# A change to a kernel

A Trainium2 kernel in Tile. Each change is traced through the code before it is run; then its result is given, and at the end why.

## The inputs

From the reference program:

~~~python
D_MODEL = 1024
BATCH = 1
SEQ = 1024
DEPTH = 1
D_PLE = 256
RWKV_WIDTH = D_MODEL // 2
HEAD_SIZE = 64
N_HEADS = RWKV_WIDTH // HEAD_SIZE
POOL_WIDTH = D_MODEL - RWKV_WIDTH
POOL_WINDOWS = (2, 4, 8, 16)
N_POOL_GROUPS = len(POOL_WINDOWS)
POOL_GROUP = POOL_WIDTH // N_POOL_GROUPS
DECAY_LORA = 64
AAA_LORA = 64
GATE_LORA = 128
RWKV_SPLITS = (RWKV_WIDTH, 2 * RWKV_WIDTH, 3 * RWKV_WIDTH, 3 * RWKV_WIDTH + DECAY_LORA, 3 * RWKV_WIDTH + DECAY_LORA + AAA_LORA)
RWKV_IN = 3 * RWKV_WIDTH + DECAY_LORA + AAA_LORA + GATE_LORA
IN_WIDTH = RWKV_IN + POOL_WIDTH
D_FF = -(-8 * D_MODEL // (3 * 256)) * 256
ALPHA = (2.0 * DEPTH) ** 0.25
BETA = (8.0 * DEPTH) ** -0.25
LN_EPS = 1e-5
GN_EPS = 1e-5 * HEAD_SIZE
kernel_name = 'hybrid_rwkv7_pool_deepnorm'
_drawn_inputs = setup_inputs
def setup_inputs(seed: int = 0) -> dict:
    key = jax.random.key(seed)
    ks = jax.random.split(key, 32)
    f32 = jnp.float32
    L, D = DEPTH, D_MODEL
    def nrm(k, shape, scale):
        return jax.random.normal(k, shape, f32) * scale
    lin = jnp.linspace(0.0, 1.0, RWKV_WIDTH, dtype=f32)
    return {
        'x': nrm(ks[0], (BATCH, SEQ, D), 1.0),
        'p': nrm(ks[1], (L, BATCH, SEQ, D_PLE), 1.0),
        'ln_in_g': 1.0 + nrm(ks[2], (D,), 0.02),
        'ln_in_b': nrm(ks[3], (D,), 0.02),
        'w_in': nrm(ks[4], (L, D, IN_WIDTH), D ** -0.5),
        'mu_shift': jax.random.uniform(ks[5], (L, RWKV_IN), f32),
        'w0': (-6.0 + 5.0 * lin ** 0.85)[None, :] + nrm(ks[6], (L, RWKV_WIDTH), 0.1),
        'wl_up': nrm(ks[7], (L, DECAY_LORA, RWKV_WIDTH), 0.1 * DECAY_LORA ** -0.5),
        'a0': nrm(ks[8], (L, RWKV_WIDTH), 0.1),
        'al_up': nrm(ks[9], (L, AAA_LORA, RWKV_WIDTH), 0.1 * AAA_LORA ** -0.5),
        'gl_up': nrm(ks[10], (L, GATE_LORA, RWKV_WIDTH), GATE_LORA ** -0.5),
        'k_k': 0.85 + nrm(ks[11], (L, RWKV_WIDTH), 0.05),
        'k_a': 1.0 + nrm(ks[12], (L, RWKV_WIDTH), 0.05),
        'r_k': nrm(ks[13], (L, N_HEADS, HEAD_SIZE), 0.1),
        'lnx_g': 1.0 + nrm(ks[14], (L, RWKV_WIDTH), 0.02),
        'lnx_b': nrm(ks[15], (L, RWKV_WIDTH), 0.02),
        'pool_w': nrm(ks[16], (L, N_POOL_GROUPS, POOL_GROUP, POOL_GROUP), POOL_GROUP ** -0.5),
        'pool_scale': 1.0 + nrm(ks[17], (L, POOL_WIDTH), 0.1),
        'w_out': nrm(ks[18], (L, D, D), BETA * D ** -0.5),
        'ln1_g': 1.0 + nrm(ks[19], (L, D), 0.02),
        'ln1_b': nrm(ks[20], (L, D), 0.02),
        'ffn_gate': nrm(ks[21], (L, D, D_FF), D ** -0.5),
        'ffn_up': nrm(ks[22], (L, D, D_FF), D ** -0.5),
        'ffn_down': nrm(ks[23], (L, D_FF, D), BETA * D_FF ** -0.5),
        'pl_proj': nrm(ks[24], (L, D_PLE, D), BETA * D_PLE ** -0.5),
        'pl_gate': nrm(ks[25], (L, D, D), D ** -0.5),
        'ln2_g': 1.0 + nrm(ks[26], (L, D), 0.02),
        'ln2_b': nrm(ks[27], (L, D), 0.02),
    }
def setup_inputs(seed=0):
    import zlib
    import numpy as np
    out = dict(_drawn_inputs(seed))
    spreads = {}
    factors = {'ln_in_b': 2.889,
     'wl_up': 8.0,
     'a0': 7.12,
     'al_up': 7.602,
     'k_k': 8.0,
     'k_a': 6.015,
     'lnx_g': 22.424,
     'lnx_b': 22.735,
     'ln1_g': 2.8,
     'ln1_b': 2.901,
     'ln2_g': 7.852,
     'ln2_b': 8.736,
     'pool_scale': 2.856}
    for name, (base, spread) in spreads.items():
        noise = np.random.default_rng([zlib.crc32(name.encode()), seed]).standard_normal(out[name].shape)
        drawn = base * np.exp(spread * noise) if base else spread * noise
        out[name] = __import__('jax').numpy.asarray(drawn.astype(out[name].dtype))
    for name, factor in factors.items():
        out[name] = (out[name] * factor).astype(out[name].dtype)
    return out
~~~

## The kernel

This version passes the check below. Parts that the changes do not touch are left out, as marked.

~~~python
import math
from contextlib import ExitStack
import concourse.bass as bass
import concourse.tile as tile
from concourse import mybir
from concourse._compat import with_exitstack
from concourse.masks import make_identity
F32 = mybir.dt.float32
F32R = mybir.dt.float32r
AF = mybir.ActivationFunctionType
ALU = mybir.AluOpType
PSUM = bass.MemoryType.PSUM
DRAM = bass.MemoryType.DRAM
AX = mybir.AxisListType
T = 1024
OUT_K = [4, 5, 6, 7, 0, 1, 2, 3]
D = 1024
KT = 8
NP = 4
CH = 64
NC = 8
NFF = 22
PLE = 256
ALPHA = 2.0 ** 0.25
LN_EPS = 1e-5
GN_EPS = 1e-5 * 64
DECAY = [7.38403150e-01, -2.23932079e-01, 3.39554149e-02, -3.43247040e-03,
         2.60245296e-04, -1.58445669e-05, 7.95516283e-07]
MU, W0, A0, KK, KA, RK, LG, LB, PS, IG, IB, MG, MB = 0, 14, 18, 22, 26, 30, 34, 38, 42, 46, 54, 62, 70
NCOL = 78
def _no(*_):
    pass
@with_exitstack
def hybrid_layer(ctx, tc, x, pT, w_in, cols, rows, lora, gl, pool_w, w_out,
                 ff_gate, ff_up, ff_down, pl_proj, pl_gate, out, dbg=_no):
    nc = tc.nc
    V, S, G, PE = nc.vector, nc.scalar, nc.gpsimd, nc.tensor
    def mm(o, l, r, a, z):
        PE.matmul(o, lhsT=l, rhs=r, start=a, stop=z)
    def mul(o, a, b):
        V.tensor_tensor(o, a, b, ALU.mult)
    cp = ctx.enter_context(tc.tile_pool(name="const", bufs=1))
    dp = ctx.enter_context(tc.tile_pool(name="scr", bufs=2, space=DRAM))
    hp = ctx.enter_context(tc.tile_pool(name="act", bufs=4))
    pa = ExitStack()
    cq = pa.enter_context(tc.tile_pool(name="const2", bufs=1))
    ident = cp.tile([128, 128], F32, name="ident")
    make_identity(nc, ident)
    bones = cq.tile([128, 128], F32, name="bones")
# ... lines 50 to 52 left out
    jm = cq.tile([128, 128], F32, name="jm")
    V.tensor_scalar(jm, bones, 1.0 / 64, None, ALU.mult)
    cmat = cq.tile([128, 128], F32, name="cmat")
    V.tensor_tensor(cmat, ident, jm, ALU.subtract)
    gmask = cq.tile([128, 128], F32, name="gmask")
    bmask = cq.tile([128, 4], F32, name="bmask")
# ... lines 59 to 70 left out
    e0 = cq.tile([128, 65 * NC + 1], F32, name="e0")
    V.memset(e0, 0.0)
    V.memset(e0[:, 0:65 * NC + 1:65], 1.0)
    cnt = cq.tile([128, 16], F32, name="cnt")
    for j in range(16):
        V.memset(cnt[:, j:j + 1], 1.0 / (j + 1))
    epsl = cp.tile([128, 1], F32, name="epsl")
    V.memset(epsl, LN_EPS)
    epsg = cq.tile([128, 1], F32, name="epsg")
    V.memset(epsg, GN_EPS)
    qb = cq.tile([128, 2], F32, name="qb")
    V.memset(qb[:, 0:1], DECAY[5])
    V.memset(qb[:, 1:2], DECAY[0])
    col = cp.tile([128, NCOL], F32, name="col")
    nc.scalar.dma_start(col, cols)
    omu = cq.tile([128, 14], F32, name="omu")
    V.tensor_scalar(omu, col[:, MU:MU + 14], -1.0, 1.0, ALU.mult, ALU.add)
    nbias = cp.tile([128, 16], F32, name="nbias")
    V.tensor_scalar(nbias[:, 0:8], col[:, IB:IB + 8], -1.0, None, ALU.mult)
    V.tensor_scalar(nbias[:, 8:16], col[:, MB:MB + 8], -1.0, None, ALU.mult)
    hw0 = cq.tile([128, 8], F32, name="hw0")
    V.tensor_scalar(hw0, col[:, W0:W0 + 8], 0.5, None, ALU.mult)
    hka = cq.tile([128, 4], F32, name="hka")
    V.tensor_scalar(hka, col[:, KA:KA + 4], 0.5, None, ALU.mult)
    oka = cq.tile([128, 4], F32, name="oka")
    V.tensor_scalar(oka, col[:, KA:KA + 4], -0.5, 1.0, ALU.mult, ALU.add)
    lor = cq.tile([128, 512], F32, name="lor")
    glw = cq.tile([128, 512], F32, name="glw")
    h_d = dp.tile([T, D], F32, name="h_d", bufs=1)
    ya_d = dp.tile([NP, 128, T], F32, name="ya_d", bufs=1)
    yb_d = dp.tile([NP, 128, T], F32, name="yb_d", bufs=1)
    e_d = dp.tile([T, D], F32, name="e_d", bufs=1)
    pe_d = dp.tile([T, D], F32, name="pe_d", bufs=1)
    m_d = dp.tile([T, D], F32, name="m_d", bufs=1)
    a_d = dp.tile([7, NFF // 2, 128, 512], F32, name="a_d", bufs=1)
    rkv_d = dp.tile([3 * NP, 128, 512], F32, name="rkv_d", bufs=1)
    st8 = cq.tile([128, NP, 64], F32, name="st8")
    mmp = ctx.enter_context(tc.tile_pool(name="mm", bufs=3, space=PSUM))
    def act_tiles(nm):
        return [hp.tile([128, KT, 512], F32R, name=f"{nm}{i}", tag="act") for i in range(4)]
    hT = act_tiles("hT")
    def stats(pool, srcs):
        n = len(srcs)
        mv = pool.tile([128, 4, 2], F32, name="mv", tag="mv", bufs=2)
        for j, src in enumerate(srcs):
            st = pool.tile([128, 2, 6], F32, name="st", tag="st", bufs=2)
            for i in range(2):
                V.bn_stats(st[:, i, :], src[:, 512 * i:512 * i + 512])
            V.bn_aggr(mv[:, j, :], st.rearrange("p a b -> p (a b)"))
        var = mv[:, 0:n, 1]
        rs = pool.tile([128, 4], F32, name="rs", tag="rs", bufs=2)[:, 0:n]
        S.activation(rs, var, AF.Abs_reciprocal_sqrt, bias=epsl)
        sd = pool.tile([128, 4], F32, name="sd", tag="sd", bufs=2)[:, 0:n]
        V.scalar_tensor_tensor(sd, var, LN_EPS, rs, ALU.add, ALU.mult)
        V.scalar_tensor_tensor(sd, sd, -0.5, rs, ALU.mult, ALU.mult)
        V.scalar_tensor_tensor(rs, sd, 1.5, rs, ALU.add, ALU.mult)
        return [mv[:, j, 0:1] for j in range(n)], [rs[:, j:j + 1] for j in range(n)]
    def center(pool, xh, on_act):
        m, rs = stats(pool, xh)
        nm = pool.tile([128, 4], F32, name="nm", tag="nm", bufs=2)
        for j, xt in enumerate(xh):
            if j not in on_act:
                V.tensor_scalar(xt, xt, m[j], rs[j], ALU.subtract, ALU.mult)
                continue
            V.scalar_tensor_tensor(nm[:, j:j + 1], m[j], -1.0, rs[j], ALU.mult, ALU.mult)
            S.activation(xt, xt, AF.Identity, bias=nm[:, j:j + 1], scale=rs[j])
    def flip(xh, hl, g, b, tmp, lo):
        for k in range(KT):
            pt = mmp.tile([128, 512], F32, name="pt", tag="mm")
            for i in range(4):
                PE.transpose(pt[:, 128 * i:128 * i + 128], xh[i][:, 128 * k:128 * k + 128], ident)
            gc, bc = col[:, g + k:g + k + 1], col[:, b + k:b + k + 1]
            h, l = hl[0][k], hl[1][k]
            S.activation(h, pt, AF.Identity, bias=bc, scale=gc)
            hb = tmp()
            nb = 0 if g == IG else 8
            S.activation(hb, h.bitcast(F32), AF.Identity, bias=nbias[:, nb + k:nb + k + 1])
            (lo[k % 2]).scalar_tensor_tensor(l, pt, gc, hb, ALU.mult, ALU.subtract)
    with pa:
        s1 = pa.enter_context(tc.tile_pool(name="a1", bufs=2))
        s2 = pa.enter_context(tc.tile_pool(name="a2", bufs=2))
        zpool = ExitStack()
        s3 = zpool.enter_context(tc.tile_pool(name="a3", bufs=2, side="right"))
        pap = pa.enter_context(tc.tile_pool(name="pa", bufs=1, space=PSUM))
        pbp = pa.enter_context(tc.tile_pool(name="pb", bufs=2, space=PSUM))
        chp = pa.enter_context(tc.tile_pool(name="chp", bufs=1, space=PSUM))
        yp = pa.enter_context(tc.tile_pool(name="yp", bufs=1, space=PSUM))
        def psa(name):
            return pap.tile([128, 512], F32, name=name, tag="pa")
        def psb(name):
            return pbp.tile([128, 512], F32, name=name, tag="pb")
        KA_BUFS = 6
        def k2(name, dt=F32, w=512):
            return s1.tile([128, w], dt, name=name, tag="k2", bufs=KA_BUFS)
        def kb(name):
            return s1.tile([128, NC, 64], F32, name=name, tag="kb", bufs=3)
        rga = s1.tile([128, D], F32, name="rga", tag="bk", bufs=2)
        rba = s1.tile([128, D], F32, name="rba", tag="bk", bufs=2)
        xs = []
        def load_x(hf):
            for i in range(4):
                tt = 4 * hf + i
                if i % 2 == 0:
                    tag, n = (("ga", 2), ("ga", 2), ("gB", 1), ("gK", 1))[2 * hf + i // 2]
                    xt2 = s2.tile([128, 2, D], F32, name=f"x{tt}", tag=tag, bufs=n)
                xt = xt2[:, i % 2, :]
                nc.sync.dma_start(xt, x[128 * tt:128 * tt + 128, :])
                xs.append(xt)
        def norm_x(hf):
            center(s1, xs[4 * hf:4 * hf + 4], ())
            flip(xs[4 * hf:4 * hf + 4], [[t[:, k, :] for k in range(KT)] for t in hT[2 * hf:2 * hf + 2]], IG, IB, lambda: k2("ht"), (V, V))
        def keep_x(hf):
            for i in range(4):
                tt = 4 * hf + i
                E = V
                E.tensor_tensor(xs[tt], xs[tt], rga, ALU.mult)
                E.tensor_tensor(xs[tt], xs[tt], rba, ALU.add)
                nc.sync.dma_start(h_d[128 * tt:128 * tt + 128, :], xs[tt])
        def z_weights(j, pre=None):
            hs, ls = [], []
            pool, th, nh, tl, nl = pre or (s3, "wh", 2, "wl", 2)
            for q in range(2):
                wr = s3.tile([128, 4, 128], F32, name="wr", tag="wr", bufs=2)
                nc.sync.dma_start(wr, w_in[j, :, 4 * q:4 * q + 4, :])
                wh = pool.tile([128, 4, 128], F32R, name="wh", tag=th, bufs=nh)
                S.copy(wh, wr)
                wl = pool.tile([128, 4, 128], F32R, name="wl", tag=tl, bufs=nl)
                V.tensor_tensor(wl, wr, wh.bitcast(F32), ALU.subtract)
                hs.append(wh)
                ls.append(wl)
            return hs, ls
        def z_part(pz, w, q, hf):
            hs, ls = w
            hh, hl = hT[2 * hf], hT[2 * hf + 1]
            for i in range(4):
                k = 4 * q + i
                mm(pz, hs[q][:, i, :], hh[:, k, :], k == 0, False)
                mm(pz, hs[q][:, i, :], hl[:, k, :], False, False)
                mm(pz, ls[q][:, i, :], hh[:, k, :], False, k == KT - 1)
        def z_mm(j):
            w = z_weights(j)
            pz = [mmp.tile([128, 512], F32, name=f"pz{hf}", tag="mm") for hf in range(2)]
            for q in range(2):
                for hf in range(2):
                    z_part(pz[hf], w, q, hf)
            return pz
        def z_shift(j, dst, pz=None):
            pz = pz or z_mm(j)
            mu, om = col[:, MU + j:MU + j + 1], omu[:, j:j + 1]
            zc = s1.tile([128, 1], F32, name="zc", tag="zc", bufs=2)
            for hf in range(2):
# ... lines 222 to 225 left out
                if hf == 0:
                    S.copy(zc, pz[hf][:, 511:512])
                else:
                    V.scalar_tensor_tensor(d[:, 0:1], zc, mu, d[:, 0:1], ALU.mult, ALU.add)
        cut = [slice(0, 512), slice(512, 1024)]
        class Proj:
            def part(self, src, cs, h, l):
                r = kb("er").rearrange("p c t -> p (c t)")
                nc.sync.dma_start(r, src[:, cs])
                S.copy(h, r)
                V.tensor_tensor(l, r, h.bitcast(F32), ALU.subtract)
                return h, l
            def tokens(self, hf):
                t = s2.tile([128, 4, 512], F32R, name="eq", tag="kt", bufs=1)
                return [self.part(pT[128 * k:128 * k + 128], cut[hf], t[:, 2 * k, :], t[:, 2 * k + 1, :]) for k in range(2)]
            def weights(self, cf):
                res = []
                for k in range(2):
                    h, l = [s1.tile([128, 512], F32R, name="ew", tag=tag, bufs=n)
                            for tag, n in (("rkv", 6), ("rkv", 6)) if cf] or                            [s1.tile([128, 512], F32R, name="ew", tag=tag, bufs=2) for tag in ("ex", "fx")]
                    res.append(self.part(pl_proj[128 * k:128 * k + 128], cut[cf], h, l))
                return res
            def out(self, q, w, hf, cf):
                for i in range(4):
                    tsl = slice(128 * i, 128 * i + 128)
                    ps = psb("pe") if i % 2 else yp.tile([128, 512], F32, name="pe", tag="py")
                    for k in range(2):
                        mm(ps, q[k][0][:, tsl], w[k][0], k == 0, False)
                        mm(ps, q[k][0][:, tsl], w[k][1], False, False)
                        mm(ps, q[k][1][:, tsl], w[k][0], False, k == 1)
                    o = s2.tile([128, 512], F32, name="eo", tag="post", bufs=2)
                    S.copy(o, ps)
                    t0 = 512 * hf + 128 * i
                    nc.sync.dma_start(pe_d[t0:t0 + 128, cut[cf]], o)
            def begin(self):
                self.q, self.w0 = self.tokens(0), self.weights(0)
                self.out(self.q, self.w0, 0, 0)
            def rest(self):
                w1 = self.weights(1)
                self.out(self.q, w1, 0, 1)
                q = self.tokens(1)
                self.out(q, w1, 1, 1)
                self.out(q, self.w0, 1, 0)
        halves = lambda t: [t[:, 0:512], t[:, 512:1024]]
        lw = s1.tile([128, T], F32, name="lw", bufs=1)
        gs = s1.tile([128, T], F32, name="gs", bufs=1)
# ... lines 272 to 278 left out
        for hf in range(2):
            norm_x(hf)
            zp.append([mmp.tile([128, 512], F32, name="pz12", tag="mm"), psb("pz13")])
# ... lines 282 to 299 left out
        HR = [slice(0, 64), slice(64, 128)]
        def front(pair, q, p, s, r, k, v):
# ... lines 302 to 323 left out
            Ep = s2.tile([128, NC, 65], F32, name="Ep", tag="ep", bufs=1)
# ... lines 325 to 329 left out
            gi = s1.tile([128, NC, 1], F32, name="gi", tag="gi", bufs=2)
            V.reciprocal(gi, Ep[:, :, 64:65])
            ge = s1.tile([128, NC, 1], F32, name="ge", tag="ge", bufs=4)
# ... lines 333 to 349 left out
            bk = s1.tile([128, NC, 128], F32, name="bk", tag="bk", bufs=2)
# ... lines 351 to 359 left out
            bv = s2.tile([128, 512], F32, name="bv", tag="bv", bufs=4)
            V.tensor_tensor(bv, pb, v, ALU.mult)
            vt = s2.tile([128, NC, 64], F32, name="vt", tag="vt", bufs=4)
# ... lines 363 to 368 left out
        def gram(pr):
            gmb = gmask[:, None, :].to_broadcast([128, 4, 128])
            gx = [s2.tile([128, 2, NC, 128], F32, name=n, tag=n, bufs=1) for n in ("gB", "gK")]
            kt2 = s2.tile([128, 2, NC, 128], F32, name="kt", tag="kt", bufs=1)
# ... lines 373 to 393 left out
        def inverse(pr):
            gB = pr["gB"]
            abf = s1.tile([128, 272], F32, name="ab", tag="ab", bufs=1)
            ab = abf[:, 0:256].rearrange("b (s t) -> b s t", t=16)
            QR = HR
            for q in range(2):
# ... lines 400 to 403 left out
                dc = s1.tile([128, NC, 16], F32, name="dc", tag="dc", bufs=2)
                V.tensor_reduce(dc, dg.rearrange("p c (q t) -> p c t q", q=4), AX.X, ALU.add)
                d1 = dp.tile([NC, 128, 16], F32, name="d1", tag="d1", bufs=4)
# ... lines 407 to 409 left out
            eff = s1.tile([128, 528], F32, name="ef", tag="ef", bufs=1)
# ... lines 411 to 416 left out
            tm = s1.tile([128, 512], F32, name="tm", tag="kb", bufs=3)
            for t in range(1, 4):
# ... lines 419 to 421 left out
                V.tensor_reduce(e4[:, :, 0:t, t:t + 1], tv, AX.X, ALU.add)
            def off(lo, n):
                mi, hi = lo + n, lo + 2 * n
                tv = tm[:, 0:n * n * n].rearrange("b (i t s) -> b i t s", t=n, s=n)
# ... lines 426 to 439 left out
            EF = []
            for q in range(2):
                d2 = dp.tile([2 * NC, 128, 16], F32, name="d2", tag="d2", bufs=4)
                nc.sync.dma_start(d2.rearrange("(x c) (a i) t -> (c a) x (i t)", x=2, i=16), ef[QR[q]])
                cc = s1.tile([128, 2 * NC, 16], F32, name="cc", tag="cc", bufs=2)
                nc.sync.dma_start(cc, d2.rearrange("g p t -> p g t"))
                E_, F_ = [s1.tile([128, NC, 64], F32, name=n, tag=n, bufs=2) for n in ("ex", "fx")]
# ... lines 447 to 451 left out
            def diag(l, rr, nm):
                ps = psb(nm)
                for c in range(NC):
                    for R in HR:
                        mm(ps[R, 64 * c:64 * c + 64], l[R, c, :], rr[R, c, :], True, True)
                return v3(ps)
# ... lines 458 to 460 left out
            for i in range(3):
                for q, (E_, n1) in enumerate(EF):
                    pz = diag(n1, rr[q], "pzz")
                    if i != 1:
                        rr[q] = kb("rr") if i == 0 else gB[:, q, :, 0:64]
                    V.tensor_tensor(rr[q], pz, E_, ALU.add)
        def chain(pr):
# ... lines 468 to 470 left out
            vt = [d["vt"] for d in tk2]
            st = [[st8[:, p, :] if s else None for p in ps_]]
            st += [[ga[:, q, c, 0:64] for q in range(2)] for c in range(NC - 1)] + [[st8[:, p, :] for p in ps_]]
            def small(nm, *parts):
                ps = chp.tile([128, 2, 64], F32, name=nm, tag="ch")
                for q in range(2):
                    for i, (l, rr) in enumerate(parts):
                        for R in HR:
                            mm(ps[R, q, :], l[q][R, :], rr[q][R, :], i == 0, i == len(parts) - 1)
                return ps
            two = lambda t, c, o: [t[:, q, c, o:o + 64] for q in range(2)]
            for c in range(NC):
                more = c + 1 < NC or s == 0
                sc = st[c]
                vc = [v[:, c, :] for v in vt]
                parts = [(two(gK, c, 0), vc)]
                if sc[0] is not None:
                    parts.append((two(ga, c, 0), sc))
                ws = s2.tile([128, 2, 64], F32, name="ws", tag="ws", bufs=2)
                V.tensor_copy(ws, small("cw", *parts))
                if more and sc[0] is not None:
                    sg = s2.tile([128, 2, 64], F32, name="sge", tag="sge", bufs=2)
                    for q in range(2):
                        S.activation(sg[:, q, :], sc[q], AF.Copy, scale=tk2[q]["ge"][:, c, :])
                pu = small("cu", (two(gB, c, 0), [ws[:, q, :] for q in range(2)]))
                V.tensor_copy(gB[:, :, c, 0:64], pu)
                if more:
                    pn = small("cs", (two(kt, c, 64), vc), (two(kt, c, 0), two(gB, c, 0)))
                    for q in range(2):
                        if sc[0] is None:
                            V.tensor_scalar(st[c + 1][q], pn[:, q, :], tk2[q]["ge"][:, c, :], None, ALU.mult)
                        else:
                            V.scalar_tensor_tensor(st[c + 1][q], pn[:, q, :], tk2[q]["ge"][:, c, :], sg[:, q, :],
                                                   ALU.mult, ALU.add)
            for q, d in enumerate(tk2):
                py = yp.tile([128, 512], F32, name="py", tag="py") if q == 0 else psb("py")
                for c in range(NC):
                    parts = [(vt[q][:, c, :], gK[:, q, c, 64:128]), (gB[:, q, c, 0:64], gB[:, q, c, 64:128])]
                    if st[c][q] is not None:
                        parts.append((st[c][q], ga[:, q, c, 64:128]))
                    for i, (l, rr) in enumerate(parts):
                        for R in HR:
                            mm(py[R, 64 * c:64 * c + 64], l[R, :], rr[R, :], i == 0, i == len(parts) - 1)
                post(d, py)
        def post(d, py):
            p, s = d["p"], d["s"]
            pt = lambda n: s2.tile([128, 512], F32, name=n, tag="post", bufs=2)
            ys = pt("ys")
            S.activation(ys, py, AF.Square)
            pvv = chp.tile([128, 512], F32, name="pvv", tag="ch")
            mm(pvv, jm, ys, True, True)
            y0 = pt("y0")
            S.activation(y0, pvv, AF.Abs_reciprocal_sqrt, bias=epsg)
            V.scalar_tensor_tensor(ys, pvv, GN_EPS, y0, ALU.add, ALU.mult)
            V.scalar_tensor_tensor(ys, ys, -0.5, y0, ALU.mult, ALU.mult)
# ... lines 526 to 528 left out
            pg = chp.tile([128, 512], F32, name="pgate", tag="ch")
            mm(pg, glw[:, 128 * p:128 * p + 128], gs[:, 512 * s:512 * s + 512], True, True)
            V.scalar_tensor_tensor(ys, ys, col[:, LB + p:LB + p + 1], pg, ALU.add, ALU.mult)
            nc.sync.dma_start(ya_d[p, :, 512 * s:512 * s + 512], ys)
            dbg(f"ya{p}{s}", ys)
        def rkv(b, p, s):
            return s1.tile([128, 512], F32, name="rkv"[b] + f"{p}{s}", tag="rkv", bufs=6)
        def z_pair(p):
            res = []
            for b in range(3):
                t = [rkv(b, p, 0), s3.tile([128, 512], F32, name="rkv"[b] + f"{p}1", tag="pg", bufs=5)]
                z_shift(4 * b + p, t)
                nc.sync.dma_start(rkv_d[3 * p + b], t[1])
                res.append(t[0])
            return res
        def z_again(p):
            res = []
            for b in range(3):
                t = rkv(b, p, 1)
                nc.sync.dma_start(t, rkv_d[3 * p + b])
                res.append(t)
            return res
        def pool_group(g):
            W = 2 << g
            def pk2(n, w=512):
                return s3.tile([128, w], F32, name=n, tag="pg", bufs=5)
            pz = z_mm(14 + g)
            res = []
            plw = s3.tile([128, 128], F32, name="plw", tag="plw", bufs=1)
            nc.sync.dma_start(plw, pool_w[:, g, :])
            uh = []
            for hf in range(2):
                u = pk2("u", w=528)
                if hf == 0:
                    G.memset(u[:, 0:16], 0.0)
                else:
                    G.tensor_copy(u[:, 0:16], uh[0][:, 512:528])
                S.copy(u[:, 16:528], pz[hf])
                uh.append(u)
            for hf in range(2):
                u = uh[hf]
                a = pk2("wsa", w=528)
                b = pk2("wsb", w=528) if W > 2 else None
                ex = W - 2
                V.tensor_tensor(a[:, 16 - ex:528], u[:, 16 - ex:528], u[:, 15 - ex:527], ALU.add)
# ... lines 574 to 580 left out
                dd = a[:, 16:528]
                n = W - 1 if hf == 0 else 0
                V.scalar_tensor_tensor(dd[:, n:], dd[:, n:], 1.0 / W, us[:, n:], ALU.mult, ALU.subtract)
                if n:
                    V.tensor_tensor(dd[:, 0:n], dd[:, 0:n], cnt[:, 0:n], ALU.mult)
                    V.tensor_tensor(dd[:, 0:n], dd[:, 0:n], us[:, 0:n], ALU.subtract)
                res.append(dd)
            return plw, res
        def pool_out(g, plw, res):
            for hf, dd in enumerate(res):
                py = mmp.tile([128, 512], F32, name="pp", tag="mm")
                mm(py, plw, dd, True, True)
                S.activation(dd, py, AF.Copy, scale=col[:, PS + g:PS + g + 1])
                nc.sync.dma_start(yb_d[g, :, 512 * hf:512 * hf + 512], dd)
                dbg(f"yb{g}{hf}", dd)
        tk = []
        def fr(t):
            s, p = divmod(t, 4)
            if t % 2 == 0:
                tk.append(dict(t=[], ga=s2.tile([128, 2, NC, 128], F32, name="ga", tag="ga", bufs=2)))
            v = z_pair(p) if s == 0 else z_again(p)
            if t < 2:
                keep_x(t)
            front(tk[-1], t % 2, p, s, *v)
        def solve(pr):
            with tc.high_priority():
                gram(pr)
                inverse(pr)
                chain(pr)
# ... lines 610 to 617 left out
        for g in (2, 1, 0):
            pools.append(pool_group(g))
            pool_out(g + 1, *pools[-2])
        pool_out(0, *pools[-1])
        zpool.close()
        ostk = ExitStack()
        s4 = ostk.enter_context(tc.tile_pool(name="a4", bufs=2, side="right"))
        wo = act_tiles("wo")
        def wo_part(i, cf):
            return [wo[i // 2][:, 4 * (i % 2) + 2 * x + cf, :] for x in range(2)]
        def out_weights():
            for i in range(8):
                k = OUT_K[i]
                for cf in range(2):
                    h, l = wo_part(i, cf)
                    r = s4.tile([128, 512], F32, name="wr4", tag="o", bufs=2)
                    nc.sync.dma_start(r, w_out[128 * k:128 * k + 128, 512 * cf:512 * cf + 512])
                    S.copy(h, r)
                    V.tensor_tensor(l, r, h.bitcast(F32), ALU.subtract)
        def mix(tt):
            tsl = slice(128 * tt, 128 * tt + 128)
            n = 8 if tt < 4 else 6
            yh, yl = [], []
            for g in range(2):
                m = (4, n - 4)[g]
                yr = s4.tile([128, 4, 128], F32, name="mr", tag="mr", bufs=1)[:, 0:m, :]
                h = s4.tile([128, 4, 128], F32R, name="mh", tag="mh", bufs=4)[:, 0:m, :]
                l = s4.tile([128, 4, 128], F32R, name="ml", tag="ml", bufs=4)[:, 0:m, :]
                nc.sync.dma_start(yr, (yb_d, ya_d)[g][0:m, :, tsl].rearrange("k p t -> p k t"))
                S.copy(h, yr)
                V.tensor_tensor(l, yr, h.bitcast(F32), ALU.subtract)
                yh += [h[:, i, :] for i in range(m)]
                yl += [l[:, i, :] for i in range(m)]
            for cf in range(2):
                cs = slice(512 * cf, 512 * cf + 512)
                o = s4.tile([128, 512], F32, name="o", tag="o", bufs=2)
                nc.sync.dma_start(o, h_d[tsl, cs])
                ps = mmp.tile([128, 512], F32, name="pm", tag="mm")
                for i in range(n):
                    wh, wl = wo_part(i, cf)
                    mm(ps, yh[i], wh, i == 0, False)
                    mm(ps, yh[i], wl, False, False)
                    mm(ps, yl[i], wh, False, i == n - 1)
                V.tensor_tensor(o, ps, o, ALU.add)
                nc.sync.dma_start(m_d[tsl, cs], o)
        out_weights()
        for tt in range(4):
            mix(tt)
    sp = ctx.enter_context(tc.tile_pool(name="b", bufs=2, reuse_waits="tile"))
    dnp = ctx.enter_context(tc.tile_pool(name="dnb", bufs=5, space=PSUM, reuse_waits="tile"))
    acc = [sp.tile([128, D], F32, name=f"acc{tt}", tag="acc", bufs=8) for tt in range(8)]
    def load_acc(tt):
        nc.sync.dma_start(acc[tt], m_d[128 * tt:128 * tt + 128, :])
    for tt in range(4):
        load_acc(tt)
    center(sp, acc[0:4], range(4))
    for tt in range(4, 8):
        mix(tt)
    ostk.close()
    bstk = ExitStack()
    bp = bstk.enter_context(tc.tile_pool(name="bp", bufs=1, side="right", reuse_waits="tile"))
    NB = {"raw": 6, "g": 4, "pu": 4, "w": 8, "a": 4}
    def small(tag, nm, dt=F32):
        return sp.tile([128, 512], dt, name=nm, tag=tag, bufs=NB[tag])
    def wide(tag, nm, dt=F32R):
        return sp.tile([128, 2, 512], dt, name=nm, tag=tag, bufs=NB[tag])
    def flat(t):
        return t.rearrange("p x c -> p (x c)")
    def big(nm):
        return bp.tile([128, KT, 512], F32R, name=nm, tag="big", bufs=3)
    def split(h, l, r):
        S.copy(h, r)
        V.tensor_tensor(l, r, h.bitcast(F32), ALU.subtract)
        return h, l
    def load(src, nm):
        r = small("raw", nm)
        nc.sync.dma_start(r.rearrange("p (k c) -> p k c", c=src.shape[2]) if len(src.shape) == 3 else r, src)
        return r
    def wsplit(r, nm):
        t = wide("w", nm)
        return split(t[:, 0, :], t[:, 1, :], r)
    b12, b11, b21, b22 = act_tiles("h1")
    h1b = [[b11, b21], [b12, b22]]
    h1p = [[[h1b[hf][k // 4][:, 4 * x + k % 4, :] for k in range(KT)] for x in range(2)]
           for hf in range(2)]
    def norm(hf):
        flip(acc[4 * hf:4 * hf + 4], h1p[hf], MG, MB, lambda: small("raw", "ht1"), (V, V))
    def brow(i, nm, tag):
        t = flat(wide(tag, nm, F32))
        nc.sync.dma_start(t, rows[i:i + 1, :].to_broadcast([128, D]))
        return t
    norm(0)
    for tt in range(4, 8):
        load_acc(tt)
    def gate_weights(cf, n):
        wg = []
        t = big("wgb") if cf else None
        for k in range(KT):
            r = load(pl_gate[128 * k:128 * k + 128, 512 * cf:512 * cf + 512], "wgr")
            if k < n:
                wg.append(wsplit(r, "wg"))
            elif cf and k >= 4:
                wg.append(split(t[:, 2 * k - 8, :], t[:, 2 * k - 7, :], r))
            else:
                wg.append(split(small("g", "wgh", F32R), small("pu", "wgl", F32R), r))
        return wg
    wg0 = gate_weights(0, 4)
    t23 = big("w23")
    w23 = []
    for i, k in enumerate((2, 3)):
        hl = [t23[:, 4 * i + 2 * x:4 * i + 2 * x + 2, :].rearrange("p c f -> p (c f)") for x in range(2)]
        for cf in range(2):
            r = load(w_out[128 * k:128 * k + 128, 512 * cf:512 * cf + 512], "w23r")
            split(hl[0][:, 512 * cf:512 * cf + 512], hl[1][:, 512 * cf:512 * cf + 512], r)
        w23.append(hl)
    yh, yl = flat(wide("a", "y23h")), flat(wide("a", "y23l"))
    for i in range(2):
        r = load(ya_d[2 + i, :, 512:1024], "y23")
        split(yh[:, 512 * i:512 * i + 512], yl[:, 512 * i:512 * i + 512], r)
    for tt in range(4, 8):
        for cf in range(2):
            cs = slice(512 * cf, 512 * cf + 512)
            ps = mmp.tile([128, 512], F32, name="pm", tag="mm")
            for i, (wh, wl) in enumerate(w23):
                tsl = slice(512 * i + 128 * tt - 512, 512 * i + 128 * tt - 384)
                mm(ps, yh[:, tsl], wh[:, cs], i == 0, False)
                mm(ps, yh[:, tsl], wl[:, cs], False, False)
                mm(ps, yl[:, tsl], wh[:, cs], False, i == 1)
            V.tensor_tensor(acc[tt][:, cs], ps, acc[tt][:, cs], ALU.add)
    wg1 = gate_weights(1, 4)
    center(sp, acc[4:8], range(4))
    norm(1)
    def embed(wg, cf, hf, also=None):
        cs = slice(512 * cf, 512 * cf + 512)
        for tt in range(4 * hf, 4 * hf + 4):
            tsl = slice(128 * tt, 128 * tt + 128)
            hsl = slice(128 * (tt % 4), 128 * (tt % 4) + 128)
            hh, hl = h1p[hf]
            pa2 = wide("a", "per", F32)
            pe, sg = pa2[:, 0, :], pa2[:, 1, :]
            nc.sync.dma_start(pe, pe_d[tsl, cs])
            ps = dnp.tile([128, 512], F32, name="pgt", tag="dn")
            for k in range(KT):
                wh, wl = wg[k]
                mm(ps, hh[k][:, hsl], wh, k == 0, False)
                mm(ps, hh[k][:, hsl], wl, False, False)
                mm(ps, hl[k][:, hsl], wh, False, k == KT - 1)
            S.activation(sg, ps, AF.Sigmoid)
            V.tensor_tensor(sg, pe, sg, ALU.mult)
            nc.sync.dma_start(e_d[tsl, cs], sg)
            if also is not None:
                also(tt % 4)
    def parts(t, k):
        return t[:, k, :].bitcast(F32), t[:, 4 + k, :].bitcast(F32)
    def keep(t, k, r):
        split(t[:, k, :], t[:, 4 + k, :], r)
    def sums13(k):
        (h11, l11), (h12, l12), (h22, l22) = [parts(t, k) for t in (b11, b12, b22)]
        t1, t3 = [small("raw", f"t{i}") for i in range(2)]
        V.tensor_tensor(t3, h22, h12, ALU.subtract)
        V.tensor_tensor(t3, t3, l12, ALU.subtract)
        V.tensor_tensor(t3, t3, l22, ALU.add)
        keep(tb3, k, t3)
        V.tensor_tensor(t1, h12, h11, ALU.subtract)
        V.tensor_tensor(t1, t1, l11, ALU.subtract)
        V.tensor_tensor(t1, t1, l12, ALU.add)
        keep(tb1, k, t1)
    def less(k, dst, b, t):
        (hb, lb), (ht, lt) = parts(b, k), parts(t, k)
        r = small("raw", "tr")
        V.tensor_tensor(r, hb, ht, ALU.subtract)
        V.tensor_tensor(r, r, lt, ALU.subtract)
        V.tensor_tensor(r, r, lb, ALU.add)
        keep(dst, k, r)
    embed(wg0, 0, 0)
    embed(wg1, 1, 0)
    tb1, tb3 = big("tb1"), big("tb3")
    wg2 = gate_weights(0, 4)
    embed(wg1, 1, 1, sums13)
    tb2 = big("tb2")
    embed(wg2, 0, 1, lambda k: less(k, tb2, b22, tb1))
    tb4 = hp.tile([128, KT, 512], F32R, name="tb4", tag="act")
    for k in range(4):
        less(k, tb4, b21, tb2)
    def seven(src, f, ps_, evict):
        a = [[load(src[f + i, :, 4 * j:4 * j + 4, :], f"a{i}{j}") for j in range(2)] for i in range(2)]
        (a11, a12), (a21, a22) = a
        w1, w2 = wsplit(a11, "p1"), wsplit(a12, "p2")
        s3 = small("raw", "s3")
        V.tensor_tensor(s3, a11, a21, ALU.subtract)
        V.tensor_tensor(a21, a21, a22, ALU.add)
        V.tensor_tensor(a11, a21, a11, ALU.subtract)
        w6, w5 = wsplit(a11, "p6"), wsplit(a21, "p5")
        V.tensor_tensor(a12, a12, a11, ALU.subtract)
        w7, w3, w4 = wsplit(s3, "p7"), wsplit(a12, "p3"), wsplit(a22, "p4")
        def prod(w, b, nm):
            ps = ps_(nm)
            for k in range(4):
                ks = slice(128 * k, 128 * k + 128)
                mm(ps, w[0][:, ks], b[:, k, :], k == 0, False)
                mm(ps, w[0][:, ks], b[:, 4 + k, :], False, False)
                mm(ps, w[1][:, ks], b[:, k, :], False, k == 3)
            return ps
        def add(ps, u, t):
            V.tensor_tensor(t, ps, u, ALU.add)
            return t
# ... lines 824 to 833 left out
    def gate_up(n, mid):
        f = 2 * n
        g = {}
        def keep_gate(i, t, ps, u, c):
            d = g[i, t] = small("g", "gs")
            V.tensor_tensor(d, ps, u, ALU.add)
            S.activation(d, d, AF.Silu)
        def save(i, t):
            nc.sync.dma_start(a_d[i, n], t)
        def keep_up(i, t, ps, u, c):
            d = g[i, t]
            c = small("pu", "c") if c is None else c
            V.tensor_tensor(c, ps, u, ALU.add)
            V.tensor_tensor(d, c, d, ALU.mult)
            if (i, t) != (0, 1):
                save({(0, 0): 0, (1, 0): 1, (1, 1): 3}[i, t], d)
        seven(ff_gate, f, lambda nm: mmp.tile([128, 512], F32, name=nm, tag="mm"), keep_gate)
        mid()
        seven(ff_up, f, lambda nm: dnp.tile([128, 512], F32, name=nm, tag="dn"), keep_up)
# ... lines 853 to 863 left out
    def fin(tt):
        a = acc[tt]
        (m,), (rs,) = stats(sp, [a])
        V.scalar_tensor_tensor(a, a, m, grows[0], ALU.subtract, ALU.mult)
        V.scalar_tensor_tensor(a, a, rs, grows[1], ALU.mult, ALU.add)
        nc.sync.dma_start(out[128 * tt:128 * tt + 128, :], a)
# ... lines 870 to 872 left out
        for cf in range(2):
# ... lines 874 to 884 left out
    NK = NFF // 2
    bstk.close()
    bq = ctx.enter_context(tc.tile_pool(name="bq", bufs=1, side="right", reuse_waits="tile"))
    px = [mmp.tile([128, 512], F32, name="px", tag="mm") for i in range(3)]
    px.append(dnp.tile([128, 512], F32, name="px", tag="dn"))
    py = [dnp.tile([128, 512], F32, name="py", tag="dn") for i in range(4)]
    t4 = bq.tile([128, NK, 512], F32, name="t4", tag="t4", bufs=1)
    def parts_of_two():
        while True:
            for _ in range(8):
                yield wide("w", "dw")
            for _ in range(4):
                t = hp.tile([128, KT, 512], F32R, name="da", tag="act")
                for i in range(4):
                    yield t[:, 2 * i:2 * i + 2, :]
            for _ in range(6):
                yield bq.tile([128, 2, 512], F32R, name="db", tag="db", bufs=6)
    room = parts_of_two()
    def two(r):
        t = next(room)
        return split(t[:, 0, :], t[:, 1, :], r)
    def a_two(i, k):
        return two(load(a_d[i, k], "ar"))
    def w_raw(j, c, k):
        f = 2 * k + j
        return load(ff_down[128 * f:128 * f + 128, 512 * c:512 * c + 512], "wdr")
    def step(ps, a, w, first, last, only=range(4)):
        for i in only:
            tsl = slice(128 * i, 128 * i + 128)
            mm(ps[i], a[0][:, tsl], w[0], first, False)
            mm(ps[i], a[0][:, tsl], w[1], False, False)
            mm(ps[i], a[1][:, tsl], w[0], False, last)
    def into(hf, cf, i, t):
        d = acc[4 * hf + i][:, 512 * cf:512 * cf + 512]
        V.tensor_tensor(d, t, d, ALU.add)
    def all_into(hf, cf, ps):
        for i in range(4):
            into(hf, cf, i, ps[i])
    us, p5 = [], []
    def up_to(ps):
        for i in range(4):
            V.tensor_tensor(us[i], ps[i], us[i], ALU.add)
# ... lines 927 to 972 left out
_SHAPES = [
# ... lines 974 to 1003 left out
def kernel(**inputs):
    import concourse.bacc as bacc
    from concourse.bass_utils import run_bass_kernel_spmd
    arrays = pack(inputs)
    nc = bacc.Bacc("TRN2", target_bir_lowering=False, num_devices=1, dynamic_dma_scratch_size=1024)
    args = [nc.dram_tensor(n, s, F32, kind="ExternalInput").ap() for n, s in _SHAPES]
    out = nc.dram_tensor("out", (T, D), F32, kind="ExternalOutput").ap()
    with tile.TileContext(nc) as tc:
        hybrid_layer(tc, *args, out)
    r = run_bass_kernel_spmd(nc, [arrays], core_ids=[0])
    return r.results[0]["out"][None]
~~~

## The check

Each version is built for the chip and then run in the instruction-level simulator with its race detector on. The run must end, and the outputs must be finite and agree with the reference within bounds. A version can fail by a data race, a semaphore race, a deadlock, NaN or inf, wrong values, a read of memory that it has not written, or a refusal by the build. The simulator fills memory that was never written with NaN and refuses most reads of bytes that still belong to an earlier tile. Tile gives a tile its slot at its first write; tiles of one tag take their slots in the order in which the code first writes them, while other ready work may be reordered; a deadlock over slots is found when the kernel is built.

## Change 1, to the kernel above

~~~diff
--- before.py
+++ after.py
@@ -109,14 +109,17 @@
     def act_tiles(nm):
         return [hp.tile([128, KT, 512], F32R, name=f"{nm}{i}", tag="act") for i in range(4)]
     hT = act_tiles("hT")
-    def stats(pool, srcs):
+    st1 = cp.tile([128, 2, 6], F32, name="st1")
+    mv1 = cp.tile([128, 4, 2], F32, name="mv1")
+    def stats(pool, srcs, mv=None):
         n = len(srcs)
-        mv = pool.tile([128, 4, 2], F32, name="mv", tag="mv", bufs=2)
-        for j, src in enumerate(srcs):
-            st = pool.tile([128, 2, 6], F32, name="st", tag="st", bufs=2)
-            for i in range(2):
-                V.bn_stats(st[:, i, :], src[:, 512 * i:512 * i + 512])
-            V.bn_aggr(mv[:, j, :], st.rearrange("p a b -> p (a b)"))
+        if mv is None:
+            mv = pool.tile([128, 4, 2], F32, name="mv", tag="mv", bufs=2)
+            for j, src in enumerate(srcs):
+                st = pool.tile([128, 2, 6], F32, name="st", tag="st", bufs=2)
+                for i in range(2):
+                    V.bn_stats(st[:, i, :], src[:, 512 * i:512 * i + 512])
+                V.bn_aggr(mv[:, j, :], st.rearrange("p a b -> p (a b)"))
         var = mv[:, 0:n, 1]
         rs = pool.tile([128, 4], F32, name="rs", tag="rs", bufs=2)[:, 0:n]
         S.activation(rs, var, AF.Abs_reciprocal_sqrt, bias=epsl)
@@ -125,8 +128,8 @@
         V.scalar_tensor_tensor(sd, sd, -0.5, rs, ALU.mult, ALU.mult)
         V.scalar_tensor_tensor(rs, sd, 1.5, rs, ALU.add, ALU.mult)
         return [mv[:, j, 0:1] for j in range(n)], [rs[:, j:j + 1] for j in range(n)]
-    def center(pool, xh, on_act):
-        m, rs = stats(pool, xh)
+    def center(pool, xh, on_act, mv=None):
+        m, rs = stats(pool, xh, mv)
         nm = pool.tile([128, 4], F32, name="nm", tag="nm", bufs=2)
         for j, xt in enumerate(xh):
             if j not in on_act:
@@ -134,7 +137,7 @@
                 continue
             V.scalar_tensor_tensor(nm[:, j:j + 1], m[j], -1.0, rs[j], ALU.mult, ALU.mult)
             S.activation(xt, xt, AF.Identity, bias=nm[:, j:j + 1], scale=rs[j])
-    def flip(xh, hl, g, b, tmp, lo):
+    def flip(xh, hl, g, b, tmp, lo, shift=None, mid=None):
         for k in range(KT):
             pt = mmp.tile([128, 512], F32, name="pt", tag="mm")
             for i in range(4):
@@ -144,8 +147,13 @@
             S.activation(h, pt, AF.Identity, bias=bc, scale=gc)
             hb = tmp()
             nb = 0 if g == IG else 8
-            S.activation(hb, h.bitcast(F32), AF.Identity, bias=nbias[:, nb + k:nb + k + 1])
+            if shift is None:
+                S.activation(hb, h.bitcast(F32), AF.Identity, bias=nbias[:, nb + k:nb + k + 1])
+            else:
+                shift.tensor_scalar(hb, h.bitcast(F32), bc, None, ALU.subtract)
             (lo[k % 2]).scalar_tensor_tensor(l, pt, gc, hb, ALU.mult, ALU.subtract)
+            if mid:
+                mid(k)
     with pa:
         s1 = pa.enter_context(tc.tile_pool(name="a1", bufs=2))
         s2 = pa.enter_context(tc.tile_pool(name="a2", bufs=2))
@@ -554,7 +562,7 @@
                 return s3.tile([128, w], F32, name=n, tag="pg", bufs=5)
             pz = z_mm(14 + g)
             res = []
-            plw = s3.tile([128, 128], F32, name="plw", tag="plw", bufs=1)
+            plw = s3.tile([128, 128], F32, name="plw", tag="plw", bufs=2)
             nc.sync.dma_start(plw, pool_w[:, g, :])
             uh = []
             for hf in range(2):
@@ -648,10 +656,13 @@
                 V.tensor_tensor(l, yr, h.bitcast(F32), ALU.subtract)
                 yh += [h[:, i, :] for i in range(m)]
                 yl += [l[:, i, :] for i in range(m)]
-            for cf in range(2):
+            def part(cf):
                 cs = slice(512 * cf, 512 * cf + 512)
-                o = s4.tile([128, 512], F32, name="o", tag="o", bufs=2)
-                nc.sync.dma_start(o, h_d[tsl, cs])
+                if tt < 4:
+                    o = s4.tile([128, 512], F32, name="o", tag="o", bufs=2)
+                    nc.sync.dma_start(o, h_d[tsl, cs])
+                else:
+                    o = acc[tt][:, cs]
                 ps = mmp.tile([128, 512], F32, name="pm", tag="mm")
                 for i in range(n):
                     wh, wl = wo_part(i, cf)
@@ -659,7 +670,15 @@
                     mm(ps, yh[i], wl, False, False)
                     mm(ps, yl[i], wh, False, i == n - 1)
                 V.tensor_tensor(o, ps, o, ALU.add)
-                nc.sync.dma_start(m_d[tsl, cs], o)
+                if tt < 4:
+                    nc.sync.dma_start(m_d[tsl, cs], o)
+                    V.bn_stats(st1[:, cf, :], o)
+            if tt >= 6:
+                return part
+            for cf in range(2):
+                part(cf)
+            if tt < 4:
+                V.bn_aggr(mv1[:, tt, :], st1.rearrange("p a b -> p (a b)"))
         out_weights()
         for tt in range(4):
             mix(tt)
@@ -668,14 +687,14 @@
     acc = [sp.tile([128, D], F32, name=f"acc{tt}", tag="acc", bufs=8) for tt in range(8)]
     def load_acc(tt):
         nc.sync.dma_start(acc[tt], m_d[128 * tt:128 * tt + 128, :])
+    for tt in range(4, 8):
+        nc.sync.dma_start(acc[tt], h_d[128 * tt:128 * tt + 128, :])
     for tt in range(4):
         load_acc(tt)
-    center(sp, acc[0:4], range(4))
-    for tt in range(4, 8):
+    center(sp, acc[0:4], range(4), mv1)
+    for tt in (4, 5):
         mix(tt)
-    ostk.close()
-    bstk = ExitStack()
-    bp = bstk.enter_context(tc.tile_pool(name="bp", bufs=1, side="right", reuse_waits="tile"))
+    late_rows = [mix(tt) for tt in (6, 7)]
     NB = {"raw": 6, "g": 4, "pu": 4, "w": 8, "a": 4}
     def small(tag, nm, dt=F32):
         return sp.tile([128, 512], dt, name=nm, tag=tag, bufs=NB[tag])
@@ -700,15 +719,24 @@
     h1b = [[b11, b21], [b12, b22]]
     h1p = [[[h1b[hf][k // 4][:, 4 * x + k % 4, :] for k in range(KT)] for x in range(2)]
            for hf in range(2)]
-    def norm(hf):
-        flip(acc[4 * hf:4 * hf + 4], h1p[hf], MG, MB, lambda: small("raw", "ht1"), (V, V))
+    def norm(hf, mid=None):
+        flip(acc[4 * hf:4 * hf + 4], h1p[hf], MG, MB, lambda: small("raw", "ht1"), (V, V), None, mid)
     def brow(i, nm, tag):
         t = flat(wide(tag, nm, F32))
         nc.sync.dma_start(t, rows[i:i + 1, :].to_broadcast([128, D]))
         return t
-    norm(0)
-    for tt in range(4, 8):
-        load_acc(tt)
+    def gate_half(k):
+        r = load(pl_gate[128 * k:128 * k + 128, 0:512], "wgr")
+        return wsplit(r, "wg") if k < 4 else split(small("g", "wgh", F32R), small("pu", "wgl", F32R), r)
+    wg0 = []
+    def between(k):
+        if k % 2:
+            late_rows[k // 4](k // 2 % 2)
+        wg0.append(gate_half(k))
+    norm(0, between)
+    ostk.close()
+    bstk = ExitStack()
+    bp = bstk.enter_context(tc.tile_pool(name="bp", bufs=1, side="right", reuse_waits="tile"))
     def gate_weights(cf, n):
         wg = []
         t = big("wgb") if cf else None
@@ -721,7 +749,6 @@
             else:
                 wg.append(split(small("g", "wgh", F32R), small("pu", "wgl", F32R), r))
         return wg
-    wg0 = gate_weights(0, 4)
     t23 = big("w23")
     w23 = []
     for i, k in enumerate((2, 3)):
~~~

### Trace

1. Hunks in order.
 - `stats`, `center`: optional `mv`; new `st1`, `mv1` in `cp` (48 and 32 bytes per partition).
 - `flip`: new `shift`, `mid`; `mid(k)` runs after each `k`.
 - `plw`: `bufs` 1 to 2, 512 bytes more in `s3`.
 - `mix`: body becomes `part(cf)`; rows `tt >= 4` accumulate into `acc[tt]`; rows 0..3 also write `st1`, `mv1`; rows 6, 7 return `part` unexecuted.
 - `acc[4:8]` loaded from `h_d`; `center` of rows 0..3 takes `mv1`; `ostk.close()` and `bp` move later.
 - `norm(0, between)`: the halves of rows 6 and 7 and the `wg0` loads run inside `flip`. Tags: `act`, `mm`, `raw`, `w`, `g`, `pu`. The old `wg0 = gate_weights(0, 4)` and the later `load_acc` loop go.

2. Statistics. Each `tt` in 0..3 writes `st1[:, 0, :]` and `st1[:, 1, :]` with `V.bn_stats(st1[:, cf, :], o)` after `V.tensor_tensor(o, ps, o, ALU.add)`, then `V.bn_aggr(mv1[:, tt, :], ...)`. Is `mv1` complete before `center(..., mv1)`? Slots 0..3 are all written, and `n` is 4. The value in `o` is the one stored to `m_d` and reloaded into `acc`. `st1` is reused by the next row, and these accesses are tracked. The operands are SBUF F32 on VectorE. This closes; the Vector same-engine read-after-write warning is met by the generated waits.

3. `flip` with `shift`. `norm_x` passes six arguments and `norm` passes `None`, so the `tensor_scalar` branch never runs and `mid` is empty for `norm_x` and `norm(1)`. Closed.

4. `plw` and space. `s3` grows 512 bytes and `cp` by 80 bytes before any padding. The total cannot be formed from the printed lines. `sp` and `s4` were already open together; `bp` still opens after `ostk.close()`. No finding.

5. Rows 4..7 into `acc`. `acc[tt]` is filled by `nc.sync.dma_start(acc[tt], h_d[...])` before `o = acc[tt][:, cs]` is read. `h_d` is written in `keep_x`; calls of it with `t < 2` cover `hf` 0 and 1, all eight rows. Tag `acc` has `bufs=8` for eight tiles, so the new write order 4..7, 0..3 needs no release. The later `w23` addition needs the partial sum in `acc[tt]`, and the late parts precede it. Closed.

6. Held `mix` operands. `late_rows` holds `mh`, `ml` of rows 6 and 7: two tiles each per row, four of each, with `bufs=4`. Rows 4 and 5 finish earlier and release theirs. `mr` has one slot, freed after each split. This fits exactly.

7. `between`. For `k` = 1, 3, 5, 7 the calls are `late_rows[0](0)`, `late_rows[0](1)`, `late_rows[1](0)`, `late_rows[1](1)`. All four halves occur once. `wg0` gets k = 0..3 in `w` (4 of 8) and k = 4..7 in `g` and `pu` (4 of 4). `load` and `wsplit` are defined above it; `big` is not called, so the later `bp` is no name problem.

8. Tag `act`. `hp` has `bufs=4`. `wo = act_tiles("wo")` holds all four slots after `out_weights`. `act_tiles("h1")` needs slots at first write. Which `wo` tiles are still needed inside `norm(0)`? The late rows have `n = 6`, so `wo_part(i, cf)` with i = 0..5 reads `wo[i // 2]`, that is `wo[0]`, `wo[1]`, `wo[2]`, for each `cf`. Only `wo[3]` (i = 6, 7) is finished, after row 3. So one slot is free until the last late half, at k = 7, has run.

9. What `norm(0)` writes. `h1p[0][x][k]` is `h1b[0][k // 4][:, 4 * x + k % 4, :]` with `h1b[0] = [b11, b21]`. For k = 0..3 the tile is `b11`, which takes the slot of `wo[3]`. At k = 4 `S.activation(h, pt, ...)` is the first write of `b21`, which needs a second slot. `wo[0]`, `wo[1]` and `wo[2]` are each read by `late_rows[1](1)`, issued in `mid(7)`. Thus the k = 4 activation waits for matmuls that the code writes later, at k = 7.

10. Can the scheduler run those matmuls ahead, since other ready work may be reordered? The matmuls of `late_rows[1]` depend on `mh`, `ml`, `wo` and `acc`, not on `b21`. The obstacle would be their PSUM tile `pm`, tag `mm`, `bufs=3`, shared with `pt`. First writes in tag `mm` follow the code's order: `pt0, pt1, pm, pt2, pt3, pm, pt4, pt5, pm, pt6, pt7, pm`.

11. Walk from k = 4. `pt4` is transposed into a slot and is read by the activation that writes `b21`, so it is held. `pt5` is held likewise, since h[5] is also in `b21`. The `pm` of `late_rows[1](0)` takes the third slot, is added into `acc[7]` by VectorE and is released. `pt6` takes that slot and is held, because its activation also writes `b21`. `pt7` then needs a slot while `pt4`, `pt5` and `pt6` fill all three. The last `pm` comes after `pt7`.

12. The cycle: `b21` waits for a release of `wo[0..2]`; that release waits for the last `pm`; that waits for a `mm` slot after `pt7`; that waits for `pt4` to be read; and that read is the instruction waiting for `b21`. Could another `act` tile be released? `b11` is kept for `embed` and `sums13`, and `hT` gave its slots to `wo`. No other pool serves `act` or `mm`; `dnp` has its own tag `dn`. Nothing breaks the cycle.

13. Does the earlier half matter? At k = 1 and 3, `late_rows[0]` runs with `b11` already placed, so `pt0..pt3` drain normally. The stall begins only at k = 4. In the old order all of `mix` stood before `norm(0)`, so all of `wo` could be released first.

14. Remaining places. `raw` stalls behind `ht1` of k = 4 in the same cycle, adding nothing new. `mv1`, `acc` and `h_d` showed no wrong value or unwritten read. The cycle does not depend on timing, since order within a tag is fixed. Forecast: the build finds a deadlock over slots, between tags `act` and `mm`, at the first write of `b21`.

Verdict before the run: it deadlocks (chance of passing: 4 in 100).

### Result

The version deadlocked.

~~~text
DeadlockException: Deadlock detected!
Tile h12_6058 (needed by I-6161, InstActivation from kernel.py::147) is waiting for a slot of tag 'act' of pool 'act' (bufs=4); all of that tag's slots are held by h11_6057, wo0_5524, wo1_5525, wo2_5526.
Tile pt_6221 (needed by I-6222, InstMatmult from kernel.py::144) is waiting for a slot of tag 'mm' of pool 'mm' (bufs=3); all of that tag's slots are held by pt_6156, pt_6171, pt_6206.
If the tiles on a line above must be live at the same time, raise bufs= for their tag or give some of them another tag.
  line 1038, in kernel: with tile.TileContext(nc) as tc:
~~~

## Trying a fix

Steps 8 to 12 found it: `h12_6058` is `b21`, refused a slot of `act` by `h11_6057` (`b11`) and `wo0` to `wo2`; `pt_6156`, `pt_6171`, `pt_6206` are `pt4` to `pt6`, and `pt_6221` is `pt7`. Every late half has to precede k = 4.

~~~diff
--- before.py
+++ after.py
@@ -731,6 +731,6 @@
     wg0 = []
     def between(k):
-        if k % 2:
-            late_rows[k // 4](k // 2 % 2)
+        if k < 4:
+            late_rows[k // 2](k % 2)
         wg0.append(gate_half(k))
     norm(0, between)
~~~

All four late halves now follow k = 0 to 3, whose activations write only `b11`. The last `pm` precedes `pt4` in tag `mm`, so `wo0` to `wo2` are released without `b21`, which then takes one of their slots. Each half still runs once, and no tile is added. The gate weights still need 4 of 8 `w` slots and 4 of 4 in `g` and `pu`. A fault hidden after the deadlock is the remaining risk, judged small. Chance of passing: 85 in 100.

The patched version passed the check.

The pass confirms that the order of first writes was the fault and that no second one hid behind it for the check; the patched version was not run on a chip. "Every late half has to precede k = 4" is too strong: by step 11's walk the last `pm` could still take the third `mm` slot after `pt4` and `pt5`. The patch cures the cycle; it places no late half among k = 4 to 7 any more.

## Why change 1 failed

A tile that waits for its slot holds up every later first write of its tag. So a reader that must run before an old tile is released may not need a slot that, in its tag's order, comes free only after an instruction that waits for that release has run. The check states that first writes in a tag follow code order. Before the change every `mix` stood before `norm(0)`, so no reader of `wo` came after a writer of `b21`.

On a chip. The build stops while the instructions are being ordered, so no program exists and nothing reaches a chip.

The trace in hindsight. Steps 8 and 9 decided it, and they hold: only `wo[3]` was free, and `b21` was first written at k = 4. Steps 10 to 12 then closed the loop through `mm`, and the message agrees with that walk. Step 10 names `acc` among what the matmuls of `late_rows[1]` depend on; only the add after them reads it, which changes nothing in the cycle. Step 5 leans on left-out calls of `fr` for `h_d`. Step 4 left the space total open; the patched version adds no tile and builds, so the total fits. The message does not name the stall of `raw` that step 14 claims.

To carry over. When a change moves the last readers of old tiles in among the first writers of new tiles of the same tag, count at each loop trip how many old tiles are still to be read, and check whether those readers need a slot, of any tag, that cannot come free until the blocked writers have run.
